# Gated convolution, pooling and feed-forward layer over prompt and sample columns

A Trainium2 kernel in Tile, and a series of changes to it. Each change is traced through the code, then its result is given.

The kernel runs one layer over 2128 columns in three blocks of 708, 708 and 712 columns, the sample columns riding at the end of block 2. Each fp32 operand of `gemm` is split into a high and a low F32R part, and `gemm` adds three matmuls per 128-row slice and column range into a `ps` tile in PSUM. The work is a list of `units` (matmuls followed by a post, mostly on Scalar and Vector) and of generator `tasks` (norms, convolutions, activations), which `drip`, `flush` and `force` interleave by the time model `Pace`, so that one fixed code order results under `tc.manual_schedule()`. Activations share 52 slots of tag "s", weights pass through `raw`, `wh` and `wl`, sample state and small operands lie in `mpool`, and four `ps` slots serve PE. Semaphores are generated from the tile accesses, and a slot is handed on when all accesses of the tile that held it are over.

## The inputs

The reference program's inputs, by name, type and shape:

~~~text
x_prompt: float32 [1, 2048, 1024]
x_sample: float32 [8, 8, 1024]
state_conv: float32 [1, 8, 30, 1024]
state_pool: float32 [1, 8, 15, 1024]
state_ffn: float32 [1, 8, 2, 5632]
meta_tokens: float32 [16, 1024]
norm1_g: float32 [1, 1024]
w_in: float32 [1, 1024, 5120]
conv_dw: float32 [1, 31, 1024]
conv_b: float32 [1, 1024]
ln_g: float32 [1, 1024]
ln_b: float32 [1, 1024]
w_conv_out: float32 [1, 1024, 1024]
w_pool: float32 [1, 4, 256, 256]
pool_scale: float32 [1, 1024]
w_out: float32 [1, 1024, 1024]
norm2_g: float32 [1, 1024]
w_up: float32 [1, 1024, 5632]
ffn_dw: float32 [1, 3, 5632]
w_down: float32 [1, 2816, 1024]
final_g: float32 [1024]
~~~

## The kernel

This version passes the check below.

~~~python
import sys
from contextlib import ExitStack
import concourse.bass as bass
import concourse.tile as tile
from concourse import mybir
from concourse._compat import with_exitstack
F32 = mybir.dt.float32
F32R = mybir.dt.float32r
I32 = mybir.dt.int32
AF = mybir.ActivationFunctionType
ALU = mybir.AluOpType
P = 128
D = 1024
KC = D // P
F = 2816
FC = F // P
CW = 31
HC = CW - 1
WINS = (2, 4, 8, 16)
HP = 15
NS = 8
TS = 8
NSAMP = NS * TS
N_META = 16
SEQ = 2048
NP_ALL = N_META + SEQ
EPS = 1e-6
MAGIC = float(0x5F3759DF)
NBLK = 3
SBLK = 2
TOT = NP_ALL + NSAMP
_W = TOT // NBLK // 4 * 4
WIDTHS = [_W + 4 * (i >= NBLK - (TOT - NBLK * _W) // 4) for i in range(NBLK)]
assert sum(WIDTHS) == TOT and all(w % 4 == 0 for w in WIDTHS)
COL0 = [sum(WIDTHS[:i]) for i in range(NBLK)]
NPB = [w - (NSAMP if i == SBLK else 0) for i, w in enumerate(WIDTHS)]
WMAX = max(WIDTHS)
O_N1, O_N2, O_FG, O_CB, O_LG, O_LB, O_PS, O_DW = 0, 8, 16, 24, 32, 40, 48, 56
O_FD = O_DW + KC * CW
O_IC = O_FD + 2 * FC * 3
O_ID = O_IC + 4 * 16
NCST = O_ID + P
S_SLOTS = 52
S_COLS = max(HC + WMAX, WMAX + 2)
W_BUFS = 4
RAW_BUFS = 2
F_GROUPS = (6, 6, 5, 5)
LEAD = 4
SURE = 2
MARGIN = 1.0
LATE = 110.0
AHEAD = 4
RESERVE = 3
SLACK = 0.0
OWN = 2
POOL_ORDER = (1, 0, 3, 2)
BOTH, FIRST, SECOND = (0, 1), (0,), (1,)
SPLIT = (FIRST, SECOND)
class Pace:
    def __init__(self):
        self.free = dict(pe=0.0, dve=0.0, act=0.0, pool=0.0, dma=0.0)
        self.log = {}
        self.ring = {}
    @staticmethod
    def span(ap):
        return ap.offset, ap.offset + 1 + sum((n - 1) * s for s, n in ap.ap[1:])
    def over(self, ap):
        lo, hi = self.span(ap)
        return [v for (a, b), v in self.log.get(ap.tensor.name, {}).items() if a < hi and lo < b]
    def ready(self, ap, eng=None):
        return max((v[0][0] + (LATE if v[0][1] != eng else 0.0) for v in self.over(ap)), default=0.0)
    def put(self, eng, cost, outs, ins, late=0.0):
        t = self.free[eng]
        for ap in ins:
            t = max(t, self.ready(ap, eng))
        for ap in outs:
            t = max([t] + [e + (LATE if who != eng else 0.0) for v in self.over(ap) for e, who in v])
        self.free[eng] = t + cost * (MARGIN if eng == "dve" else 1.0)
        for k, aps in enumerate((outs, ins)):
            for ap in aps:
                v = self.log.setdefault(ap.tensor.name, {}).setdefault(self.span(ap), [(0.0, ""), (0.0, "")])
                v[k] = max(v[k], (self.free[eng] + late, eng))
    def alloc(self, tag, bufs, ap):
        ring = self.ring.setdefault(tag, [])
        if len(ring) >= bufs:
            old = self.log.get(ring[-bufs], {})
            end = max((max(v) for v in old.values()), default=(0.0, ""))
            self.log.setdefault(ap.tensor.name, {})[self.span(ap)] = [end, (0.0, "")]
        ring.append(ap.tensor.name)
        return ap
class Unit:
    def __init__(self, w, mm, post, needs, wait):
        self.w, self.mm, self.post, self.needs, self.wait = w, mm, post, needs, wait
        self.joined = False
class Task:
    def __init__(self, name, gen):
        self.name, self.gen, self.done, self.cond, self.start, self.after = name, gen, False, None, 0, ()
@with_exitstack
def trunk(ctx: ExitStack, tc: tile.TileContext, A, O):
    nc = tc.nc
    cpool = ctx.enter_context(tc.tile_pool(name="cpool", bufs=1))
    spool = ctx.enter_context(tc.tile_pool(name="spool", bufs=S_SLOTS))
    wpool = ctx.enter_context(tc.tile_pool(name="wpool", bufs=W_BUFS))
    mpool = ctx.enter_context(tc.tile_pool(name="mpool", bufs=2))
    ppool = ctx.enter_context(tc.tile_pool(name="ppool", bufs=4, space=bass.MemoryType.PSUM))
    pace = Pace()
    uid = [0]
    def nm(s):
        uid[0] += 1
        return f"{s}_{uid[0]}"
    def S(cols, dt=F32, what="s"):
        assert cols <= S_COLS
        t = spool.tile([P, cols], dt, tag="s", name=nm(what))
        held.append(t)
        return t
    held = []
    def room(k):
        def ok():
            held[:] = [t for t in held if sys.getrefcount(t) > 3]
            return len(held) + k <= S_SLOTS - RESERVE
        if not ok():
            yield "room", ok
    def PSUM():
        return pace.alloc("ps", 4, ppool.tile([P, 2, 512], F32, tag="ps", name=nm("ps")))
    def size(ap):
        n = 1
        for d in ap.shape[1:]:
            n *= d
        return n
    def tt(out, a, b, op):
        nc.vector.tensor_tensor(out=out, in0=a, in1=b, op=op)
        pace.put("dve", size(out) / 0.96 + 68, [out], [a, b])
    def stt(out, a, s, b, op0, op1):
        nc.vector.scalar_tensor_tensor(out=out, in0=a, scalar=s, in1=b, op0=op0, op1=op1)
        pace.put("dve", size(out) / 0.96 + (68 if isinstance(s, float) else 129), [out], [a, b])
    def ts(out, a, s1, s2, op0, op1=None):
        if op1 is None:
            nc.vector.tensor_scalar(out=out, in0=a, scalar1=s1, scalar2=None, op0=op0)
        else:
            nc.vector.tensor_scalar(out=out, in0=a, scalar1=s1, scalar2=s2, op0=op0, op1=op1)
        pace.put("dve", size(out) / 1.92 + 130, [out], [a])
    def act(out, a, func, **kw):
        nc.scalar.activation(out, a, func, **kw)
        ptr = sum(not isinstance(v, float) for v in kw.values())
        pace.put("act", size(out) / 1.2 + 93 + 93 * ptr + 51 * (a.space == bass.MemoryType.PSUM), [out], [a])
    def pcopy(out, a):
        nc.gpsimd.tensor_copy(out, a)
        pace.put("pool", 220.0, [out], [a])
    def load(out, src):
        nc.sync.dma_start(out=out, in_=src)
        pace.put("dma", size(out) * P * 4 / 340.0, [out], [], late=2000.0)
    def store(dst, src):
        nc.sync.dma_start(out=dst, in_=src)
        pace.put("dma", size(src) * P * 4 / 340.0, [], [src], late=2000.0)
    def mm(out, lhsT, rhs, start, stop, rate=1.0):
        nc.tensor.matmul(out, lhsT=lhsT, rhs=rhs, start=start, stop=stop)
        pace.put("pe", size(out) * rate / 2.4 + 2.5, [out], [lhsT, rhs])
    def split(src, hi, lo):
        act(hi, src, AF.Copy)
        tt(lo, src, hi.bitcast(F32), ALU.subtract)
    cst = cpool.tile([P, NCST], F32, tag="cst", name="cst")
    half = cpool.tile([P, O_FD - O_LG], F32, tag="half", name="half")
    ones = cpool.tile([P, P], F32, tag="ones", name="ones")
    ahist = cpool.tile([P, KC, HC], F32, tag="ahist", name="ahist")
    phist = cpool.tile([P, KC, HP], F32, tag="phist", name="phist")
    hhist = [cpool.tile([P, KC, 2], F32R, tag=f"hhist{i}", name=f"hhist{i}") for i in range(2)]
    uhist = cpool.tile([P, 2 * FC, 2], F32, tag="uhist", name="uhist")
    def col(o):
        return cst[:, o : o + 1]
    def hcol(o):
        return half[:, o - O_LG : o - O_LG + 1]
    def hw(b):
        return WIDTHS[b] // 2
    def cols(b, ts_):
        return ts_[0] * hw(b), (ts_[-1] + 1) * hw(b)
    def sb(ap, b, ts_):
        c0, c1 = cols(b, ts_)
        return ap[:, c0:c1].rearrange("p (a c) -> p a c", a=len(ts_))
    def ps_of(ps, b, ts_, off=0):
        return ps[:, : len(ts_), off : off + hw(b)]
    R = {}
    wq = []
    wsplits = {}
    wstate = {"load": 0, "split": 0, "done": 0}
    def w_loads():
        while wstate["load"] < min(len(wq), wstate["done"] + RAW_BUFS):
            src, n = wq[wstate["load"]][:2]
            raw = pace.alloc("raw", RAW_BUFS, wpool.tile([P, n], F32, tag="raw", name=nm("raw"), bufs=RAW_BUFS))
            load(raw, src)
            wq[wstate["load"]].append(raw)
            wstate["load"] += 1
    def w_split(i):
        while len(wq[i]) < 3:
            yield "cond", lambda: len(wq[i]) > 2
        n, raw = wq[i][1], wq[i][2]
        wh = pace.alloc("wh", W_BUFS, wpool.tile([P, n], F32R, tag="wh", name=nm("wh")))
        wl = pace.alloc("wl", W_BUFS, wpool.tile([P, n], F32R, tag="wl", name=nm("wl")))
        wq[i].append((wh, wl))
        yield "at", max(pace.ready(wh), pace.ready(raw))
        act(wh, raw, AF.Copy)
        yield at(wh)
        tt(wl, raw, wh.bitcast(F32), ALU.subtract)
        wstate["done"] += 1
        w_loads()
    def w_start(first):
        w_loads()
        while wstate["split"] < min(len(wq), first + LEAD):
            j = wstate["split"]
            wsplits[j] = Task(("w", j), w_split(j))
            wstate["split"] += 1
    def w_ahead(i, first):
        w_start(first)
        for j in sorted(wsplits):
            if j > min(i + SURE, first + LEAD - 1):
                break
            t = wsplits.pop(j)
            while not t.done:
                step(t, True)
    def gemm(ps, w, pairs, rng, woff=0):
        wh, wl = w
        last = len(pairs) - 1
        for k, (xh, xl) in enumerate(pairs):
            w0 = woff + k * P
            for i, (c0, c1) in enumerate(rng):
                o = ps[:, i, : c1 - c0]
                mm(o, wl[:, w0 : w0 + P], xh[:, c0:c1], k == 0, False)
                mm(o, wh[:, w0 : w0 + P], xl[:, c0:c1], False, False)
                mm(o, wh[:, w0 : w0 + P], xh[:, c0:c1], False, k == last)
            yield
    def rng(b, ts_, halo=0):
        h = hw(b)
        return [(t * h, (t + 1) * h + halo) for t in ts_]
    def at(ap):
        return "at", pace.ready(ap)
    def rsums(acc, n):
        ps = PSUM()
        k = 1 if n <= 512 else 2
        for t in range(k):
            mm(ps[:, t, : n // k], ones, acc[:, t * (n // k) : (t + 1) * (n // k)], True, True, 4.0)
        return ps[:, :k, : n // k]
    def rstd_of(src, n):
        acc = yield from sumsq(src, n)
        yield at(acc)
        halves = 1 if n <= 512 else 2
        h = n // halves
        at_ = [(t, c) for t in range(halves) for c in [*range(0, h - P + 1, P)] + [h - P] * (h % P > 0)]
        k = len(at_)
        ps = PSUM()
        for j, (t, c) in enumerate(at_):
            mm(ps[:, 0, j : j + 1], acc[:, t * h + c : t * h + c + P], ones[:, :1], True, True, 64.0)
        del acc
        yield at(ps)
        w = mpool.tile([P, 3, 8], F32, tag="rs", name=nm("rs"), bufs=3)
        v, r, t2 = (w[:, i, :k] for i in range(3))
        ts(v, ps[:, 0, :k], EPS, None, ALU.add)
        ts(r.bitcast(I32), v.bitcast(I32), 1, None, ALU.logical_shift_right)
        ts(r.bitcast(I32), r.bitcast(I32), -1.0, MAGIC, ALU.mult, ALU.add)
        for _ in range(3):
            tt(t2, r, r, ALU.mult)
            stt(t2, t2, -0.5, v, ALU.mult, ALU.mult)
            stt(r, t2, 1.5, r, ALU.add, ALU.mult)
        for j, (t, c) in enumerate(at_):
            mm(ps[:, t, c : c + P], w[:, 1, j : j + 1].to_broadcast([P, P]), cst[:, O_ID : O_ID + P], True, True, 4.0)
        yield at(ps)
        yield from room(1)
        out = S(n)
        act(out.rearrange("p (a c) -> p a c", a=halves), ps[:, :halves, :h], AF.Copy)
        yield at(out)
        return out
    def sumsq(src, n):
        acc, prev = None, None
        for c in range(KC):
            s = yield from src(c)
            yield from room(2 if acc is None else 1)
            q = S(n)
            act(q, s, AF.Square)
            del s
            if prev is not None:
                yield at(q)
                if acc is None:
                    acc = S(n)
                    tt(acc, prev, q, ALU.add)
                else:
                    tt(acc, acc, q, ALU.add)
            prev = q
        return acc
    def x_load(b, c, c0=0, c1=None):
        c1 = WIDTHS[b] if c1 is None else c1
        x = S(c1 - c0)
        load(x, A["x"][c, :, COL0[b] + c0 : COL0[b] + c1])
        return x
    def staggered(first):
        prev = None
        for c in range(KC + 1):
            cur = None
            if c < KC:
                cur = first(c)
                if not isinstance(cur, tuple):
                    cur = yield from cur
            if prev:
                x, hi, lo = prev
                yield at(hi)
                tt(lo, x, hi.bitcast(F32), ALU.subtract)
                del x, hi, lo
            prev = cur
            yield
    def norm1_first(ts_):
        c0, c1 = cols(0, ts_)
        xs = [x_load(0, c, c0, c1) for c in range(KC)]
        yield at(xs[0])
        def src(c):
            yield
            return xs[c]
        r = yield from rstd_of(src, c1 - c0)
        if ts_[0] == 0:
            R["h", 0] = [(S(WIDTHS[0], F32R), S(WIDTHS[0], F32R)) for _ in range(KC)]
        def first(c):
            stt(xs[c], xs[c], col(O_N1 + c), r, ALU.mult, ALU.mult)
            act(R["h", 0][c][0][:, c0:c1], xs[c], AF.Copy)
            return xs[c], *(x[:, c0:c1] for x in R["h", 0][c])
        yield from staggered(first)
    def norm1_rstd(b):
        W = WIDTHS[b]
        yield from room(3)
        xs = [x_load(b, c) for c in range(2)]
        def src(c):
            x = xs.pop(0)
            if c + 2 < KC:
                xs.append(x_load(b, c + 2))
            yield at(x)
            return x
        R["rstd1", b] = yield from rstd_of(src, W)
    def h_make(b, last):
        while ("rstd1", b) not in R:
            yield "cond", lambda: ("rstd1", b) in R
        W, r = WIDTHS[b], R["rstd1", b]
        xs = []
        h = []
        R["h", b] = h
        def first(c):
            while len(xs) + c < min(c + AHEAD, KC):
                yield from room(1)
                xs.append(x_load(b, len(xs) + c))
            x = xs.pop(0)
            yield at(x)
            stt(x, x, col(O_N1 + c), r, ALU.mult, ALU.mult)
            yield from room(2)
            hi, lo = S(W, F32R), S(W, F32R)
            act(hi, x, AF.Copy)
            h.append((hi, lo))
            return x, hi, lo
        yield from staggered(first)
        if last:
            del R["rstd1", b]
    def past(b, key, c, rows, src, bufs):
        if NPB[b] == WIDTHS[b]:
            return None
        def pre():
            t = mpool.tile([P, NS, rows + TS], F32, tag=key, name=nm(key), bufs=bufs)
            load(t, A[src][c])
            R[key, c] = t
        return pre
    def gate_post(b, c, ts_, ps):
        if ts_[0] == 0:
            R["t", b, c] = S(WIDTHS[b])
        act(sb(R["t", b, c], b, ts_), ps_of(ps, b, ts_), AF.Tanh, scale=0.5)
        yield
    def value_post(b, c, ts_, ps):
        n, h, t = NPB[b], hw(b), R["t", b, c]
        if ts_[0] == 0:
            a = S(HC + n)
            pcopy(a[:, :HC], ahist[:, c, :])
            R["a", b, c] = [a, None, 0]
        a = R["a", b, c][0]
        if n == WIDTHS[b]:
            stt(sb(a[:, HC:], b, ts_), sb(t, b, ts_), 1.0, ps_of(ps, b, ts_), ALU.add, ALU.mult)
        else:
            s = R["sa", c]
            stt(a[:, HC : HC + h], t[:, :h], 1.0, ps[:, 0, :h], ALU.add, ALU.mult)
            stt(a[:, HC + h : HC + n], t[:, h:n], 1.0, ps[:, 1, : n - h], ALU.add, ALU.mult)
            new = t[:, n:].rearrange("p (a c) -> p a c", a=NS)
            stt(new, new, 1.0, ps[:, 1, n - h : h].rearrange("p (a c) -> p a c", a=NS), ALU.add, ALU.mult)
            ts(s[:, :, HC:], new, 0.5, None, ALU.mult)
            store(O["conv_s"][c], s)
            R["a", b, c][1] = 1
        if ts_[-1] == 1:
            pcopy(ahist[:, c, :], a[:, n : n + HC])
            R["a", b, c][2] = 1
            del R["t", b, c]
        yield
    def sample_conv(c):
        ok = lambda: R.get(("a", SBLK, c), (0, 0, 0))[1]
        while not ok():
            yield "cond", ok
        s = R.pop(("sa", c))
        o = mpool.tile([P, NS, TS], F32, tag="sc", name=nm("sc"), bufs=KC)
        k = CW - 1
        act(o, s[:, :, k : k + TS], AF.Identity, scale=col(O_DW + c * CW + k), bias=col(O_CB + c))
        odd = mpool.tile([P, NS, TS], F32, tag="sc2", name=nm("sc2"), bufs=1)
        ts(odd, s[:, :, 1 : 1 + TS], col(O_DW + c * CW + 1), None, ALU.mult)
        yield at(o)
        for k in [0, *range(2, CW - 1)]:
            acc = odd if k % 2 else o
            stt(acc, s[:, :, k : k + TS], col(O_DW + c * CW + k), acc, ALU.mult, ALU.add)
            if k % 2:
                yield
        tt(o, o, odd, ALU.add)
        R["sc", c] = o
    def conv_pair(b, c):
        n = NPB[b]
        both = []
        for cc in (c, c + 1):
            ok = lambda cc=cc: R.get(("a", b, cc), (0, 0, 0))[2] and (n == WIDTHS[b] or ("sc", cc) in R)
            while not ok():
                yield "cond", ok
        yield from room(2)
        for cc in (c, c + 1):
            a = R.pop(("a", b, cc))[0]
            cv = S(WIDTHS[b])
            R["cv", b, cc] = cv
            both.append((cc, a, cv))
            k = CW - 1
            act(cv[:, :n], a[:, k : k + n], AF.Identity, scale=hcol(O_DW + cc * CW + k), bias=col(O_CB + cc))
            if n != WIDTHS[b]:
                act(cv[:, n:].rearrange("p (a c) -> p a c", a=NS), R.pop(("sc", cc)), AF.Copy)
            yield at(cv)
        for k in range(CW - 1):
            for cc, a, cv in both:
                stt(cv[:, :n], a[:, k : k + n], hcol(O_DW + cc * CW + k), cv[:, :n], ALU.mult, ALU.add)
                yield
    def conv_norm(b):
        W = WIDTHS[b]
        def sums(c):
            if c % 2 == 0:
                yield from conv_pair(b, c)
            yield
            return R["cv", b, c]
        acc = None
        for c in range(KC):
            cv = yield from sums(c)
            if c == 1:
                yield from room(1)
                acc = S(W)
                tt(acc, R["cv", b, 0], cv, ALU.add)
            elif c:
                tt(acc, acc, cv, ALU.add)
        yield at(acc)
        ps = rsums(acc, W)
        del acc
        yield at(ps)
        yield from room(1)
        mu = S(W)
        act(mu.rearrange("p (a c) -> p a c", a=2), ps, AF.Copy)
        def src(c):
            if c == 0:
                yield at(mu)
            cv = R["cv", b, c]
            tt(cv, cv, mu, ALU.subtract)
            yield
            return cv
        R["rstd", b] = yield from rstd_of(src, W)
    def silu(b):
        while ("rstd", b) not in R:
            yield "cond", lambda: ("rstd", b) in R
        W, r = WIDTHS[b], R.pop(("rstd", b))
        R["s", b] = []
        stage = {}
        for c in range(KC + 2):
            if c < KC:
                yield from room(3)
                cv = R.pop(("cv", b, c))
                tt(cv, cv, r, ALU.mult)
                t = S(W)
                act(t, cv, AF.Tanh, scale=hcol(O_LG + c), bias=hcol(O_LB + c))
                act(cv, cv, AF.Identity, scale=hcol(O_LG + c), bias=hcol(O_LB + c))
                stage[c] = (cv, t)
                del cv, t
            if 0 < c <= KC:
                cv, t = stage.pop(c - 1)
                yield at(cv)
                stt(t, t, 1.0, cv, ALU.add, ALU.mult)
                hi, lo = S(W, F32R), S(W, F32R)
                act(hi, t, AF.Copy)
                stage[c - 1] = (t, hi, lo)
                del cv, t, hi, lo
            if c > 1:
                t, hi, lo = stage.pop(c - 2)
                yield at(hi)
                tt(lo, t, hi.bitcast(F32), ALU.subtract)
                R["s", b].append((hi, lo))
                del t, hi, lo
            yield
    def pool_post(b, c, ps):
        W, h, n = WIDTHS[b], hw(b), NPB[b]
        samp = n != W
        g = c // 2
        u = S(HP + n)
        pcopy(u[:, :HP], phist[:, c, :])
        if samp:
            us = R.pop(("su", c))
            act(u[:, HP : HP + h], ps[:, 0, :h], AF.Copy)
            act(u[:, HP + h : HP + n], ps[:, 1, : n - h], AF.Copy)
            act(us[:, :, HP:], ps[:, 1, n - h : h].rearrange("p (a c) -> p a c", a=NS), AF.Copy)
            store(O["pool_s"][c], us)
        else:
            act(sb(u[:, HP:], b, BOTH), ps_of(ps, b, BOTH), AF.Copy)
        pcopy(phist[:, c, :], u[:, n : n + HP])
        yield at(u)
        def window(u):
            cur, step, L = u, 1, u.shape[-1]
            while step < WINS[g]:
                if len(u.shape) == 2:
                    nxt = S(L)
                else:
                    nxt = mpool.tile(list(u.shape), F32, tag="pu2", name=nm("uw"), bufs=2)
                lo = 2 * step - 1
                tt(nxt[..., lo:L], cur[..., lo:L], cur[..., lo - step : L - step], ALU.add)
                cur, step = nxt, 2 * step
            return cur
        cur = window(u)
        pf = S(W)
        inv = 1.0 / WINS[g]
        stt(pf[:, :n], cur[:, HP : HP + n], inv, u[:, HP : HP + n], ALU.mult, ALU.subtract)
        if samp:
            cs = window(us)
            o = pf[:, n:].rearrange("p (a c) -> p a c", a=NS)
            stt(o, cs[:, :, HP:], inv, us[:, :, HP:], ALU.mult, ALU.subtract)
        if b == 0:
            e = mpool.tile([P, 16], F32, tag="e", name=nm("e"), bufs=2)
            tt(e, cur[:, HP : HP + 16], cst[:, O_IC + 16 * g : O_IC + 16 * g + 16], ALU.mult)
            tt(pf[:, :16], e, u[:, HP : HP + 16], ALU.subtract)
        hi, lo = S(W, F32R), S(W, F32R)
        act(hi, pf, AF.Copy)
        yield at(hi)
        tt(lo, pf, hi.bitcast(F32), ALU.subtract)
        R["p", b, c] = (hi, lo)
    def wp_post(b, c, ps):
        q = S(WIDTHS[b])
        act(sb(q, b, BOTH), ps_of(ps, b, BOTH), AF.Copy, scale=hcol(O_PS + c))
        R["pb", b, c] = q
        yield
    def gb_post(b, c, ps):
        t = S(WIDTHS[b])
        act(sb(t, b, BOTH), ps_of(ps, b, BOTH), AF.Tanh, scale=0.5)
        yield at(t)
        q = R["pb", b, c]
        stt(q, t, 1.0, q, ALU.add, ALU.mult)
    def ga_post(b, c, ps):
        t = S(WIDTHS[b])
        act(sb(t, b, BOTH), ps_of(ps, b, BOTH), AF.Tanh, scale=0.5)
        R["ta", b, c] = t
        yield
    def co_post(b, c, ps):
        W = WIDTHS[b]
        t, q = R.pop(("ta", b, c)), R.pop(("pb", b, c))
        stt(sb(t, b, BOTH), sb(t, b, BOTH), 1.0, ps_of(ps, b, BOTH), ALU.add, ALU.mult)
        stt(q, t, 0.5, q, ALU.mult, ALU.add)
        hi, lo = S(W, F32R), S(W, F32R)
        act(hi, q, AF.Copy)
        yield at(hi)
        tt(lo, q, hi.bitcast(F32), ALU.subtract)
        R.setdefault(("m", b), []).append((hi, lo))
    def x_again(b):
        for c in range(KC):
            R["x1", b, c] = x_load(b, c)
        yield
    def add_post(b, c, ts_, ps, key):
        x = R["x1", b, c]
        tt(sb(x, b, ts_), sb(x, b, ts_), ps_of(ps, b, ts_), ALU.add)
        if key:
            for t in ts_:
                R[key, b, t] = c + 1
        yield
    def x_part(b, ts_, key):
        c0, c1 = cols(b, ts_)
        def src(c):
            ok = lambda: all(R.get((key, b, t), 0) > c for t in ts_)
            while not ok():
                yield "cond", ok
            x = R["x1", b, c][:, c0:c1]
            yield at(x)
            return x
        return src
    def norm2(b, ts_):
        W, n = WIDTHS[b], NPB[b]
        c0, c1 = cols(b, ts_)
        r = yield from rstd_of(x_part(b, ts_, "x1n"), c1 - c0)
        if ts_[0] == 0:
            R["h2", b] = []
        def first(c):
            yield from room(3)
            t = S(c1 - c0)
            stt(t, R["x1", b, c][:, c0:c1], col(O_N2 + c), r, ALU.mult, ALU.mult)
            if ts_[0] == 0:
                pair = S(W + 2, F32R), S(W + 2, F32R)
                for i in range(2):
                    pcopy(pair[i][:, :2], hhist[i][:, c, :])
                R["h2", b].append(pair)
            hi, lo = (x[:, 2 + c0 : 2 + c1] for x in R["h2", b][c])
            act(hi, t, AF.Copy)
            return t, hi, lo
        yield from staggered(first)
        if ts_[-1] == 1 and b + 1 < NBLK:
            for c in range(KC):
                for i in range(2):
                    pcopy(hhist[i][:, c, :], R["h2", b][c][i][:, n : n + 2])
    def up_conv(b, m, ts_, ps, t):
        W, h, n = WIDTHS[b], hw(b), NPB[b]
        w = [col(O_FD + 3 * m + k) for k in range(3)]
        o = sb(t, b, ts_)
        act(o, ps_of(ps, b, ts_, 2), AF.Copy, scale=w[2])
        samp = n != W and ts_[-1] == 1
        if samp:
            us = R.pop(("sf", m))
            new = ps[:, len(ts_) - 1, 2 + n - h : 2 + h].rearrange("p (a c) -> p a c", a=NS)
            act(us[:, :, 2:], new, AF.Copy)
        yield at(t)
        stt(o, ps_of(ps, b, ts_, 1), w[1], o, ALU.mult, ALU.add)
        stt(o, ps_of(ps, b, ts_, 0), w[0], o, ALU.mult, ALU.add)
        if samp:
            o = t[:, n:].rearrange("p (a c) -> p a c", a=NS)
            ts(o, us[:, :, 2:], w[2], None, ALU.mult)
            stt(o, us[:, :, 1 : 1 + TS], w[1], o, ALU.mult, ALU.add)
            stt(o, us[:, :, 0:TS], w[0], o, ALU.mult, ALU.add)
            store(O["ffn_s"][m], us)
        if b == NBLK - 1 and ts_[-1] == 1:
            act(uhist[:, m, :], ps[:, len(ts_) - 1, n - h : 2 + n - h], AF.Copy)
    def v_post(b, f, ts_, ps):
        if ts_[0] == 0:
            R["v", b, f] = S(WIDTHS[b])
        yield from up_conv(b, f, ts_, ps, R["v", b, f])
    def g_post(b, f, ts_, ps):
        if ts_[0] == 0:
            R["g", b, f] = S(WIDTHS[b])
            R["f", b, f] = S(WIDTHS[b], F32R), S(WIDTHS[b], F32R)
        t, v = R["g", b, f], R["v", b, f]
        yield from up_conv(b, FC + f, ts_, ps, t)
        c0, c1 = cols(b, ts_)
        t, v = t[:, c0:c1], v[:, c0:c1]
        act(t, t, AF.Gelu_apprx_tanh)
        yield at(t)
        tt(v, v, t, ALU.mult)
        hi, lo = (x[:, c0:c1] for x in R["f", b, f])
        act(hi, v, AF.Copy)
        yield at(hi)
        tt(lo, v, hi.bitcast(F32), ALU.subtract)
        if ts_[-1] == 1:
            del R["v", b, f], R["g", b, f]
    def final(b, ts_):
        c0, c1 = cols(b, ts_)
        r = yield from rstd_of(x_part(b, ts_, "x2n"), c1 - c0)
        for c in range(KC):
            x = R["x1", b, c][:, c0:c1]
            stt(x, x, col(O_FG + c), r, ALU.mult, ALU.mult)
            store(O["y"][c, :, COL0[b] + c0 : COL0[b] + c1], x)
            if ts_[-1] == 1:
                del R["x1", b, c]
            yield
    units = []
    tasks = {}
    order = []
    mark = {}
    def W(src):
        wq.append([src, src.shape[1]])
        return len(wq) - 1
    def join(first):
        for u in units[first + 1 :]:
            u.joined = True
    def add_task(name, gen, start=0, after=()):
        tasks[name] = t = Task(name, gen)
        t.start, t.after = start, after
        order.append(t)
    def std_unit(w, pairs, b, ts_, post, needs=(), wait=False, halo=0, pre=None, drop=None):
        box = []
        def mmf(w):
            if pre:
                pre()
            ps = PSUM()
            box.append(ps)
            yield from gemm(ps, w, pairs(), rng(b, ts_, halo))
            if drop:
                del R[drop]
        def after():
            ps = box.pop()
            yield at(ps)
            yield from post(ps)
        units.append(Unit(w, mmf, after, needs, wait))
    def gate(b, c, w, nd, ts_=BOTH):
        std_unit(w, lambda: R["h", b], b, ts_, lambda ps: gate_post(b, c, ts_, ps), nd)
    def value(b, c, w, nd, ts_=BOTH, drop=False):
        std_unit(
            w, lambda: R["h", b], b, ts_, lambda ps: value_post(b, c, ts_, ps), nd,
            pre=past(b, "sa", c, HC, "st_conv", 3), drop=("h", b) if drop else None,
        )
    def w_gate(c):
        return W(A["w_in"][KC + c])
    def w_value(c):
        return W(A["w_in"][c])
    def G_first(own):
        halves = [(("h1", 0, FIRST),), (("h1", 0, SECOND),)]
        ws = [w_gate(0), w_value(0), w_gate(1)]
        for ts_, nd in zip(SPLIT, halves):
            i = len(units)
            gate(0, 0, ws[0], nd, ts_)
            value(0, 0, ws[1], nd, ts_)
            gate(0, 1, ws[2], nd, ts_)
            join(i)
        n0, n1 = halves[1], (("h1", 1),)
        value(0, 1, w_value(1), n0)
        for c in range(2, KC):
            both = c >= own
            w = w_gate(c)
            gate(0, c, w, n0)
            if both:
                gate(1, c, w, n1)
            w = w_value(c)
            value(0, c, w, n0)
            if both:
                value(1, c, w, n1)
        for c in range(own):
            gate(1, c, w_gate(c), n1)
            value(1, c, w_value(c), n1, drop=c == own - 1)
    def G(b, nd):
        i = len(units)
        gate(b, 0, w_gate(0), nd)
        value(b, 0, w_value(0), nd)
        gate(b, 1, w_gate(1), nd)
        join(i)
        value(b, 1, w_value(1), nd)
        for c in range(2, KC):
            gate(b, c, w_gate(c), nd)
            value(b, c, w_value(c), nd, drop=c == KC - 1)
    def in_unit(b, part, c, post, nd, pre=None, drop=None):
        std_unit(
            W(A["w_in"][part * KC + c]), lambda: R["h", b], b, BOTH, lambda ps: post(b, c, ps), nd, pre=pre, drop=drop
        )
    def PG(b, nd, ga):
        def zp(c):
            in_unit(b, 2, c, pool_post, nd, past(b, "su", c, HP, "st_pool", 3))
        def wp(g):
            box = []
            def mmf(w):
                for d in range(2):
                    ps = PSUM()
                    box.append(ps)
                    yield from gemm(ps, w, [R["p", b, 2 * g + k] for k in range(2)], rng(b, BOTH), d * 2 * P)
                for k in range(2):
                    del R["p", b, 2 * g + k]
            def post():
                for d in range(2):
                    yield from wp_post(b, 2 * g + d, box.pop(0))
            units.append(Unit(W(A["w_pool"][g]), mmf, post, nd, True))
        i = len(units)
        order_ = POOL_ORDER
        zs = [c for g in order_ for c in (2 * g, 2 * g + 1)]
        for k in range(3):
            zp(zs[k])
        if b:
            join(i)
        zp(zs[3])
        for k, g in enumerate(order_):
            if k == 2:
                mark["mid", b] = len(units)
            if 0 < k < 3:
                zp(zs[2 * k + 2])
                zp(zs[2 * k + 3])
            elif k and ga:
                in_unit(b, 3, 0, ga_post, nd)
                in_unit(b, 3, 1, ga_post, nd)
            wp(g)
            for c in (2 * g, 2 * g + 1):
                in_unit(b, 4, c, gb_post, nd)
        if ga:
            for c in range(2, KC):
                in_unit(b, 3, c, ga_post, nd, drop=("h", b) if c == KC - 1 else None)
    def C(b, nd, ga):
        mark["C", b] = len(units)
        for c in range(KC):
            if ga:
                in_unit(b, 3, c, ga_post, nd, drop=("h", b) if c == KC - 1 else None)
            std_unit(
                W(A["w_co"][c]), lambda: R["s", b], b, BOTH, lambda ps, c=c: co_post(b, c, ps), (("s", b),),
                drop=("s", b) if c == KC - 1 else None,
            )
            if not ga and c == 2:
                join(mark["C", b])
    def WO(b, parts):
        mark["WO", b] = len(units)
        for ts_ in parts:
            for c in range(KC):
                std_unit(
                    W(A["w_out"][c]), lambda: R["m", b], b, ts_,
                    lambda ps, c=c, ts_=ts_: add_post(b, c, ts_, ps, "x1n"), (("x", b),), wait=c == 0,
                    drop=("m", b) if ts_ == parts[-1] and c == KC - 1 else None,
                )
    def up(b, m, w, nd, ts_=BOTH):
        f = m % FC
        std_unit(
            w, lambda: R["h2", b], b, ts_, lambda ps: (g_post if m >= FC else v_post)(b, f, ts_, ps), nd, halo=2,
            pre=past(b, "sf", m, 2, "st_ffn", 3) if ts_[-1] == 1 else None,
            drop=("h2", b) if m == 2 * FC - 1 and ts_[-1] == 1 else None,
        )
    def w_up(m):
        return W(A["w_up"][m])
    def DN(b, f0, f1, parts=(BOTH,)):
        for ts_ in parts:
            for c in range(KC):
                def after(ps, c=c, ts_=ts_):
                    yield from add_post(b, c, ts_, ps, "x2n" if f1 == FC else None)
                    if c == KC - 1 and ts_[-1] == 1:
                        for f in range(f0, f1):
                            del R["f", b, f]
                std_unit(
                    W(A["w_dn"][c][:, f0 * P : f1 * P]), lambda: [R["f", b, f] for f in range(f0, f1)],
                    b, ts_, after, (), c == 0,
                )
    def FF(b, parts, last_parts):
        ws = [w_up(0), w_up(FC), w_up(1)]
        for ts_ in parts:
            i = len(units)
            for m, w in zip((0, FC, 1), ws):
                up(b, m, w, (("h2", b, ts_),), ts_)
            join(i)
        nd = (("h2", b, parts[-1]),)
        f0, pend = 0, None
        for gs in F_GROUPS:
            for f in range(f0, f0 + gs):
                if f > 1:
                    up(b, f, w_up(f), nd)
                if f:
                    up(b, FC + f, w_up(FC + f), nd)
                if f == f0 and pend:
                    DN(b, *pend)
                    pend = None
            pend = (f0, f0 + gs)
            f0 += gs
        mark["up_end", b] = len(units)
        DN(b, *pend, last_parts)
    G_first(OWN)
    PG(0, (("h1", 0, SECOND),), True)
    parts = {0: SPLIT, NBLK - 1: SPLIT}
    for b in range(NBLK):
        if b:
            PG(b, (("h1b", b),), False)
        C(b, (("h1b", b),), b > 0)
        WO(b, parts.get(b, (BOTH,)))
        if 0 < b < NBLK - 1:
            mark["G", b + 1] = len(units)
            G(b + 1, (("h1", b + 1),))
        FF(b, parts.get(b, (BOTH,)), SPLIT if b == NBLK - 1 else (BOTH,))
    add_task(("h1", 0, FIRST), norm1_first(FIRST))
    add_task(("h1", 0, SECOND), norm1_first(SECOND))
    for b in range(NBLK):
        if b + 1 < NBLK:
            add_task(("r1", b + 1), norm1_rstd(b + 1), mark["WO", b] if b else 0)
            add_task(("h1", b + 1), h_make(b + 1, False), mark["WO", b] if b else 0, [("r1", b + 1)])
        if b == 0:
            add_task(("cv", 0), conv_norm(0))
        add_task(("s", b), silu(b), mark["mid", b] if b else mark["C", 0] - 2, [("cv", b)])
        add_task(("x", b), x_again(b), mark["WO", b])
        for ts_ in parts.get(b, (BOTH,)):
            add_task(("h2", b, ts_), norm2(b, ts_))
        for ts_ in SPLIT if b == NBLK - 1 else (BOTH,):
            add_task(("y", b, ts_), final(b, ts_))
        if b + 1 < NBLK:
            add_task(("h1b", b + 1), h_make(b + 1, True), mark["up_end", b], [("r1", b + 1)])
            if b + 1 == SBLK:
                for c in range(KC):
                    add_task(("sc", c), sample_conv(c))
            add_task(("cv", b + 1), conv_norm(b + 1), after=[("sc", c) for c in range(KC)] if b + 1 == SBLK else ())
    now = {"i": 0}
    def step(t, force=False):
        if not force and t.cond is not None and t.cond[0] != "at" and not t.cond[1]():
            return False
        t.cond = None
        try:
            y = next(t.gen)
        except StopIteration:
            t.done = True
            return True
        t.cond = y
        if force and y is not None and y[0] == "cond" and not y[1]():
            raise RuntimeError(f"{t.name} can't be forced")
        return True
    posts = []
    def wait(t):
        return t.cond[1] if t.cond is not None and t.cond[0] == "at" else 0.0
    def under_way():
        posts[:] = [t for t in posts if not t.done]
        for j in [j for j in wsplits if wsplits[j].done]:
            del wsplits[j]
        return posts + [wsplits[j] for j in sorted(wsplits)] + [t for t in order if not t.done and t.start <= now["i"]]
    def force(name):
        t = tasks[name]
        for other in t.after:
            force(other)
        free = pace.free
        while not t.done:
            if wait(t) <= free["dve"]:
                step(t, True)
                continue
            live = [o for o in under_way() if o is not t]
            if any(wait(o) <= free["dve"] and step(o) for o in live):
                continue
            o = min([t] + [o for o in live if free["dve"] < wait(o)], key=wait)
            free["dve"] = wait(o)
            step(o, o is t)
    def flush(keep):
        while len(posts) > keep:
            t = posts.pop(0)
            while not t.done:
                step(t, True)
    def drip():
        free = pace.free
        while free["dve"] < free["pe"] - SLACK:
            live = under_way() if free["act"] < free["pe"] else posts + [wsplits[j] for j in sorted(wsplits)]
            live = [t for t in live if not t.done]
            if any(wait(t) <= free["dve"] and step(t) for t in live):
                continue
            soon = [t for t in live if free["dve"] < wait(t) < free["pe"] - SLACK]
            if not soon:
                break
            t = min(soon, key=wait)
            free["dve"] = wait(t)
            step(t)
    with tc.manual_schedule():
        nc.gpsimd.memset(ones, 1.0 / D)
        w_start(0)
        step(tasks["h1", 0, FIRST], True)
        load(cst, A["cst"])
        step(tasks["h1", 0, SECOND], True)
        act(half, cst[:, O_LG:O_FD], AF.Copy, scale=0.5)
        nc.gpsimd.memset(ahist, 0.0)
        nc.gpsimd.memset(phist, 0.0)
        for i in range(2):
            nc.gpsimd.memset(hhist[i].bitcast(F32), 0.0)
        oldest = [u.w for u in units]
        for i in reversed(range(len(units) - 1)):
            oldest[i] = min(oldest[i], oldest[i + 1])
        i = 0
        while i < len(units):
            now["i"] = i
            e = i + 1
            while e < len(units) and units[e].joined:
                e += 1
            group = units[i:e]
            needs = [name for u in group for name in u.needs]
            flush(0 if group[0].wait or any(not tasks[name].done for name in needs) else 1)
            if i == 0:
                force(needs[0])
            w_ahead(max(u.w for u in group), oldest[i])
            for name in needs:
                force(name)
            turns = [u.mm(wq[u.w][3]) for u in group]
            while turns:
                turns = [t for t in turns if next(t, turns) is not turns]
            for u in group:
                posts.append(Task("post", u.post()))
            drip()
            i = e
        flush(0)
        for t in order:
            force(t.name)
        o = S(KC * HC).rearrange("p (a c) -> p a c", a=KC)
        act(o, ahist, AF.Copy, scale=0.5)
        store(O["conv_p"], o)
        store(O["pool_p"], phist)
        store(O["ffn_p"], uhist)
_OUTS = {
    "y": (KC, P, TOT),
    "conv_p": (P, KC, HC),
    "pool_p": (P, KC, HP),
    "ffn_p": (P, 2 * FC, 2),
    "conv_s": (KC, P, NS, HC + TS),
    "pool_s": (KC, P, NS, HP + TS),
    "ffn_s": (2 * FC, P, NS, 2 + TS),
}
def kernel(**inputs):
    import numpy as np
    import concourse.bacc as bacc
    from concourse.bass_utils import run_bass_kernel_spmd
    I = {k: np.asarray(v) for k, v in inputs.items()}
    def cols(v):
        return v.reshape(-1, P).T
    def wtiles(w):
        k, n = w.shape
        return np.ascontiguousarray(w.reshape(k // P, P, n // P, P).transpose(2, 1, 0, 3)).reshape(n // P, P, k)
    def state(s, new):
        b, r, c = s.shape
        out = np.zeros((c // P, P, b, r + new), s.dtype)
        out[:, :, :, :r] = s.transpose(2, 0, 1).reshape(c // P, P, b, r)
        return out
    prompt = np.concatenate([I["meta_tokens"], I["x_prompt"][0]], axis=0)
    samp = I["x_sample"].reshape(NSAMP, D)
    cut = sum(NPB[: SBLK + 1])
    x = np.concatenate([prompt[:cut], samp, prompt[cut:]], axis=0)
    icnt = np.zeros((4, 16), np.float32)
    for g, w in enumerate(WINS):
        icnt[g] = np.float32(1.0) / np.minimum(np.arange(16) + 1, w).astype(np.float32)
    cst = np.concatenate(
        [
            cols(I["norm1_g"][0]), cols(I["norm2_g"][0]), cols(I["final_g"]), cols(I["conv_b"][0]),
            cols(I["ln_g"][0]), cols(I["ln_b"][0]), cols(I["pool_scale"][0]),
            I["conv_dw"][0].reshape(CW, KC, P).transpose(2, 1, 0).reshape(P, KC * CW),
            I["ffn_dw"][0].reshape(3, 2 * FC, P).transpose(2, 1, 0).reshape(P, 2 * FC * 3),
            np.broadcast_to(icnt.reshape(1, 64), (P, 64)),
            np.eye(P, dtype=np.float32),
        ],
        axis=1,
    )
    arrays = {
        "x": x.T.reshape(KC, P, TOT),
        "cst": cst,
        "w_in": wtiles(I["w_in"][0]),
        "w_co": wtiles(I["w_conv_out"][0]),
        "w_out": wtiles(I["w_out"][0]),
        "w_up": wtiles(I["w_up"][0]),
        "w_dn": wtiles(I["w_down"][0]),
        "w_pool": I["w_pool"][0].reshape(4, 2, P, 2, P).transpose(0, 2, 3, 1, 4).reshape(4, P, 4 * P),
        "st_conv": state(I["state_conv"][0], TS),
        "st_pool": state(I["state_pool"][0], TS),
        "st_ffn": state(I["state_ffn"][0], TS),
    }
    arrays = {k: np.ascontiguousarray(v) for k, v in arrays.items()}
    nc = bacc.Bacc("TRN2", target_bir_lowering=False, num_devices=1)
    A = {k: nc.dram_tensor(f"in_{k}", v.shape, mybir.dt.from_np(v.dtype), kind="ExternalInput").ap() for k, v in arrays.items()}
    O = {k: nc.dram_tensor(f"out_{k}", s, F32, kind="ExternalOutput").ap() for k, s in _OUTS.items()}
    with tile.TileContext(nc) as tc:
        trunk(tc, A, O)
    r = run_bass_kernel_spmd(nc, [{f"in_{k}": v for k, v in arrays.items()}], core_ids=[0])
    o = {k: np.asarray(r.results[0][f"out_{k}"]).reshape(s) for k, s in _OUTS.items()}
    y = o["y"].reshape(D, TOT).T
    yp = np.concatenate([y[N_META:cut], y[cut + NSAMP :]], axis=0)[None]
    ys = y[cut : cut + NSAMP].reshape(NS, TS, D)
    def tail_p(t):
        p, c, r_ = t.shape
        return np.ascontiguousarray(t.transpose(2, 1, 0)).reshape(1, 1, r_, c * p)
    def tail_s(t, rows):
        c, p, b, r_ = t.shape
        return np.ascontiguousarray(t[:, :, :, r_ - rows :].transpose(2, 3, 0, 1)).reshape(1, b, rows, c * p)
    return (
        np.ascontiguousarray(yp), np.ascontiguousarray(ys),
        tail_p(o["conv_p"]), tail_p(o["pool_p"]), tail_p(o["ffn_p"]),
        tail_s(o["conv_s"], HC), tail_s(o["pool_s"], HP), tail_s(o["ffn_s"], 2),
    )
~~~

## The check

Each version is built for the chip and then run in the instruction-level simulator with its race detector on. The run must end, and the outputs must be finite and agree with the reference within bounds. A version can fail by a data race (a PSUM bank conflict among them), a semaphore race, a deadlock, NaN or inf, wrong values, a read of memory that it has not written, or a refusal by the build. The simulator fills memory that was never written with NaN and refuses most reads of bytes that still belong to an earlier tile. Tile gives a tile its slot at its first write; tiles of one tag take their slots in the order in which the code first writes them, while other ready work may be reordered; a deadlock over slots is found when the kernel is built.

## Change 1, to the kernel above

~~~diff
--- before.py
+++ after.py
@@ -751,20 +751,19 @@
                     yield from wp_post(b, 2 * g + d, box.pop(0))
             units.append(Unit(W(A["w_pool"][g]), mmf, post, nd, True))
         i = len(units)
-        order_ = POOL_ORDER
-        zs = [c for g in order_ for c in (2 * g, 2 * g + 1)]
-        for k in range(3):
-            zp(zs[k])
+        zp(0)
+        zp(1)
+        zp(2)
         if b:
             join(i)
-        zp(zs[3])
-        for k, g in enumerate(order_):
-            if k == 2:
+        zp(3)
+        for g in range(4):
+            if g == 2:
                 mark["mid", b] = len(units)
-            if 0 < k < 3:
-                zp(zs[2 * k + 2])
-                zp(zs[2 * k + 3])
-            elif k and ga:
+            if 0 < g < 3:
+                zp(2 * g + 2)
+                zp(2 * g + 3)
+            elif g and ga:
                 in_unit(b, 3, 0, ga_post, nd)
                 in_unit(b, 3, 1, ga_post, nd)
             wp(g)
~~~

The change drops POOL_ORDER from PG, so that the pooling groups run as 0, 1, 2, 3 in every block. Two things are to be checked: whether the tiles that pool_post takes without room, up to the four of the 16-wide window, stay within the S_SLOTS slots in the new order, and whether each wp(g) finds R["p", b, 2 * g] and R["p", b, 2 * g + 1] already written.

`pool_post` takes `u`, the window tiles, `pf`, `hi` and `lo` by `S`. In `window` each add reads `cur` and writes `nxt`, then `cur, step = nxt, 2 * step`, so the four tiles of the 16-wide window follow one another. At once it needs `u`, `cur`, `nxt`, then `u`, `cur`, `pf`, then `pf`, `hi`, `lo`: three slots in any group order. At `zp(7)` of block 0 there are 16 tiles of `R["h", 0]`, one `rstd1`, at most 12 for cv 0 (eight `cv`, `mu`, three in `sumsq`), ten for block 1's `a` tiles with one pair begun, four `pb`, six `p` and these three. That is 52, which is `S_SLOTS`. In blocks 1 and 2, where `x1` and `silu` tiles may join in place of those ten, units of each kind stand at the same places as before, and each `pool_post` still needs three slots and leaves two. So the posts ask at every unit for what they ask in the kernel above, and the tasks beside them ask by `room`.

`zp(0)` to `zp(3)` precede `wp(0)`, `zp(4)` and `zp(5)` precede `wp(1)`, `zp(6)` and `zp(7)` precede `wp(2)`. The `wp` unit has `wait` True, so `flush(0 ...)` finishes every earlier post, and `pool_post` ends by setting `R["p", b, c]`. Each `wp(g)` finds both pairs.

Verdict: it passes the check.

Result: the version passed the check.

## Change 2, to the kernel above

~~~diff
--- before.py
+++ after.py
@@ -48,11 +48,11 @@
 LEAD = 4
 SURE = 2
 MARGIN = 1.0
-LATE = 110.0
+LATE = 100.0
 AHEAD = 4
 RESERVE = 3
 SLACK = 0.0
-OWN = 2
+OWN = 3
 POOL_ORDER = (1, 0, 3, 2)
 BOTH, FIRST, SECOND = (0, 1), (0,), (1,)
 SPLIT = (FIRST, SECOND)
@@ -396,7 +396,7 @@
         o = mpool.tile([P, NS, TS], F32, tag="sc", name=nm("sc"), bufs=KC)
         k = CW - 1
         act(o, s[:, :, k : k + TS], AF.Identity, scale=col(O_DW + c * CW + k), bias=col(O_CB + c))
-        odd = mpool.tile([P, NS, TS], F32, tag="sc2", name=nm("sc2"), bufs=1)
+        odd = mpool.tile([P, NS, TS], F32, tag="sc2", name=nm("sc2"), bufs=2)
         ts(odd, s[:, :, 1 : 1 + TS], col(O_DW + c * CW + 1), None, ALU.mult)
         yield at(o)
         for k in [0, *range(2, CW - 1)]:
~~~

The change lowers LATE to 100.0, raises OWN to 3, and gives the sc2 tile in sample_conv two buffers. Two things are to be checked: whether value(0, c) still updates ahist before value(1, c) reads it and R["h", 1] outlives its last reader, and whether the pools, with the second sc2 slot added, still fit in a partition of SBUF.

With `OWN = 3`, `G_first` issues value(0, c) before value(1, c) for channels 3 to 7, and its tail issues value(1, 0), value(1, 1) and value(1, 2) after all of block 0. `posts` is taken in unit order, and `value_post` does its work in one step, so block 0's `pcopy(ahist[:, c, :], ...)` comes ahead of block 1's read. The last reader of `R["h", 1]` is value(1, 2), and `drop=c == own - 1` deletes it there. This place holds.

Tiles are padded to 32 bytes per partition. `cpool` takes 6048 bytes, `spool` 52 x 2976 = 154752, `wpool` (4 + 4 + 2) x 4096 = 40960, together 201760. The Trainium skill's SBUF page leaves 224 - 16 = 208 KiB after the descriptor scratch, 212992 bytes, so `mpool`, opened last in SBUF, has at most 11232. Its tags ask rs 288, sa 3648, su 2208, sf 960, sc 2048, sc2 512, pu2 1472 and e 128: 11264 bytes. That is at least 32 bytes too many, and the pool cannot be placed.

Verdict: the build refuses it.

Result: the version was refused by the build.

~~~text
ValueError: Not enough space for pool "mpool" with 11 kb per partition, max_allocated=0 in MemoryType.SB. There was 10.8125 kb per partition left
  Pool allocated at kernel.py:104
  line 1029, in kernel: trunk(tc, A, O)
~~~

## Change 3, to the kernel above

~~~diff
--- before.py
+++ after.py
@@ -27,7 +27,7 @@
 EPS = 1e-6
 MAGIC = float(0x5F3759DF)
 NBLK = 3
-SBLK = 2
+SBLK = 1
 TOT = NP_ALL + NSAMP
 _W = TOT // NBLK // 4 * 4
 WIDTHS = [_W + 4 * (i >= NBLK - (TOT - NBLK * _W) // 4) for i in range(NBLK)]
~~~

The change sets SBLK to 1, so that the sample columns ride in the middle block and not in the last. Two things are to be checked: whether every reader of an sa tile, in sample_conv and in the conv_s store, is issued before a later value(1, c) load needs its slot among three, and whether NPB, cut and the uhist columns still separate prompt from sample.

`NPB` becomes 708, 644, 712 and `cut` 1352, which is `COL0[1]` + 644; uhist is filled in block 2, which ends in prompt columns. Channels 2, 3 and 4 take the three sa slots, and the first load to need a used one, value(1, 5), comes after the fault below.

sc2 has one slot, and `sample_conv` pauses at `yield at(o)` between writing `odd` and the closing `tt(o, o, odd, ALU.add)`. In `G_first`, ("cv", 0) stands ahead of these tasks in `order`. The 60 `stt` of a `conv_pair` never wait, about 52 us, while PE passes a channel's four units in 29 us. So value_post(1, 2) and value_post(1, 3) are done when the next pair reaches `yield at(cv)`.

There `drip` steps sample_conv(2), which writes `odd` and waits for `o`, then sample_conv(3), whose `ts(odd, ...)` needs the slot. Only channel 2's later Vector reads free it, and Vector, a strict FIFO by the Trainium skill's PSUM page, holds them behind that `ts`. The `tt(wl, ...)` behind it keep both raw slots, unread results all four `ps` slots.

Verdict: it deadlocks.

Result: the version deadlocked.

~~~text
DeadlockException: Deadlock detected!
Tile raw_184_1350 (needed by I-1351, InstDMACopy from kernel.py::150) is waiting for a slot of tag 'raw' of pool 'wpool' (bufs=2); all of that tag's slots are held by raw_162_1084, raw_170_1215.
Tile sc2_183_1347 (needed by I-1348, InstTensorScalarPtr from kernel.py::138) is waiting for a slot of tag 'sc2' of pool 'mpool' (bufs=1); all of that tag's slots are held by sc2_181_1343.
Tile ps_195_1548 (needed by I-1549, InstMatmult from kernel.py::156) is waiting for a slot of tag 'ps' of pool 'ppool' (bufs=4); all of that tag's slots are held by ps_175_1285, ps_186_1359, ps_188_1420, ps_193_1488.
If the tiles on a line above must be live at the same time, raise bufs= for their tag or give some of them another tag.
  line 1028, in kernel: with tile.TileContext(nc) as tc:
~~~

## Change 4, on top of change 1

~~~diff
--- before.py
+++ after.py
@@ -27,7 +27,7 @@
 EPS = 1e-6
 MAGIC = float(0x5F3759DF)
 NBLK = 3
-SBLK = 2
+SBLK = 1
 TOT = NP_ALL + NSAMP
 _W = TOT // NBLK // 4 * 4
 WIDTHS = [_W + 4 * (i >= NBLK - (TOT - NBLK * _W) // 4) for i in range(NBLK)]
@@ -42,18 +42,17 @@
 NCST = O_ID + P
 S_SLOTS = 52
 S_COLS = max(HC + WMAX, WMAX + 2)
-W_BUFS = 4
+W_BUFS = 3
 RAW_BUFS = 2
 F_GROUPS = (6, 6, 5, 5)
-LEAD = 4
-SURE = 2
+LEAD = 3
+SURE = 1
 MARGIN = 1.0
-LATE = 110.0
+LATE = 100.0
 AHEAD = 4
 RESERVE = 3
 SLACK = 0.0
-OWN = 2
-POOL_ORDER = (1, 0, 3, 2)
+OWN = 3
 BOTH, FIRST, SECOND = (0, 1), (0,), (1,)
 SPLIT = (FIRST, SECOND)
 class Pace:
@@ -250,7 +249,7 @@
             mm(ps[:, 0, j : j + 1], acc[:, t * h + c : t * h + c + P], ones[:, :1], True, True, 64.0)
         del acc
         yield at(ps)
-        w = mpool.tile([P, 3, 8], F32, tag="rs", name=nm("rs"), bufs=3)
+        w = mpool.tile([P, 3, 8], F32, tag="rs", name=nm("rs"), bufs=4)
         v, r, t2 = (w[:, i, :k] for i in range(3))
         ts(v, ps[:, 0, :k], EPS, None, ALU.add)
         ts(r.bitcast(I32), v.bitcast(I32), 1, None, ALU.logical_shift_right)
@@ -375,59 +374,45 @@
         if n == WIDTHS[b]:
             stt(sb(a[:, HC:], b, ts_), sb(t, b, ts_), 1.0, ps_of(ps, b, ts_), ALU.add, ALU.mult)
         else:
-            s = R["sa", c]
+            s = R.pop(("sa", c))
             stt(a[:, HC : HC + h], t[:, :h], 1.0, ps[:, 0, :h], ALU.add, ALU.mult)
             stt(a[:, HC + h : HC + n], t[:, h:n], 1.0, ps[:, 1, : n - h], ALU.add, ALU.mult)
             new = t[:, n:].rearrange("p (a c) -> p a c", a=NS)
             stt(new, new, 1.0, ps[:, 1, n - h : h].rearrange("p (a c) -> p a c", a=NS), ALU.add, ALU.mult)
             ts(s[:, :, HC:], new, 0.5, None, ALU.mult)
             store(O["conv_s"][c], s)
-            R["a", b, c][1] = 1
+            R["a", b, c][1] = s
         if ts_[-1] == 1:
             pcopy(ahist[:, c, :], a[:, n : n + HC])
             R["a", b, c][2] = 1
             del R["t", b, c]
         yield
-    def sample_conv(c):
-        ok = lambda: R.get(("a", SBLK, c), (0, 0, 0))[1]
-        while not ok():
-            yield "cond", ok
-        s = R.pop(("sa", c))
-        o = mpool.tile([P, NS, TS], F32, tag="sc", name=nm("sc"), bufs=KC)
-        k = CW - 1
-        act(o, s[:, :, k : k + TS], AF.Identity, scale=col(O_DW + c * CW + k), bias=col(O_CB + c))
-        odd = mpool.tile([P, NS, TS], F32, tag="sc2", name=nm("sc2"), bufs=1)
-        ts(odd, s[:, :, 1 : 1 + TS], col(O_DW + c * CW + 1), None, ALU.mult)
-        yield at(o)
-        for k in [0, *range(2, CW - 1)]:
-            acc = odd if k % 2 else o
-            stt(acc, s[:, :, k : k + TS], col(O_DW + c * CW + k), acc, ALU.mult, ALU.add)
-            if k % 2:
-                yield
-        tt(o, o, odd, ALU.add)
-        R["sc", c] = o
     def conv_pair(b, c):
         n = NPB[b]
         both = []
         for cc in (c, c + 1):
-            ok = lambda cc=cc: R.get(("a", b, cc), (0, 0, 0))[2] and (n == WIDTHS[b] or ("sc", cc) in R)
-            while not ok():
-                yield "cond", ok
+            while R.get(("a", b, cc), (0, 0, 0))[2] == 0:
+                yield "cond", lambda cc=cc: R.get(("a", b, cc), (0, 0, 0))[2]
         yield from room(2)
         for cc in (c, c + 1):
-            a = R.pop(("a", b, cc))[0]
+            a, s, _ = R.pop(("a", b, cc))
             cv = S(WIDTHS[b])
             R["cv", b, cc] = cv
-            both.append((cc, a, cv))
+            both.append((cc, a, s, cv))
             k = CW - 1
             act(cv[:, :n], a[:, k : k + n], AF.Identity, scale=hcol(O_DW + cc * CW + k), bias=col(O_CB + cc))
-            if n != WIDTHS[b]:
-                act(cv[:, n:].rearrange("p (a c) -> p a c", a=NS), R.pop(("sc", cc)), AF.Copy)
+            if s is not None:
+                o = cv[:, n:].rearrange("p (a c) -> p a c", a=NS)
+                act(o, s[:, :, k : k + TS], AF.Identity, scale=col(O_DW + cc * CW + k), bias=col(O_CB + cc))
             yield at(cv)
         for k in range(CW - 1):
-            for cc, a, cv in both:
+            for cc, a, s, cv in both:
                 stt(cv[:, :n], a[:, k : k + n], hcol(O_DW + cc * CW + k), cv[:, :n], ALU.mult, ALU.add)
                 yield
+            for cc, a, s, cv in both:
+                if s is not None:
+                    o = cv[:, n:].rearrange("p (a c) -> p a c", a=NS)
+                    stt(o, s[:, :, k : k + TS], col(O_DW + cc * CW + k), o, ALU.mult, ALU.add)
     def conv_norm(b):
         W = WIDTHS[b]
         def sums(c):
@@ -690,7 +675,7 @@
     def value(b, c, w, nd, ts_=BOTH, drop=False):
         std_unit(
             w, lambda: R["h", b], b, ts_, lambda ps: value_post(b, c, ts_, ps), nd,
-            pre=past(b, "sa", c, HC, "st_conv", 3), drop=("h", b) if drop else None,
+            pre=past(b, "sa", c, HC, "st_conv", 8), drop=("h", b) if drop else None,
         )
     def w_gate(c):
         return W(A["w_in"][KC + c])
@@ -796,7 +781,7 @@
         f = m % FC
         std_unit(
             w, lambda: R["h2", b], b, ts_, lambda ps: (g_post if m >= FC else v_post)(b, f, ts_, ps), nd, halo=2,
-            pre=past(b, "sf", m, 2, "st_ffn", 3) if ts_[-1] == 1 else None,
+            pre=past(b, "sf", m, 2, "st_ffn", 4) if ts_[-1] == 1 else None,
             drop=("h2", b) if m == 2 * FC - 1 and ts_[-1] == 1 else None,
         )
     def w_up(m):
@@ -863,10 +848,7 @@
             add_task(("y", b, ts_), final(b, ts_))
         if b + 1 < NBLK:
             add_task(("h1b", b + 1), h_make(b + 1, True), mark["up_end", b], [("r1", b + 1)])
-            if b + 1 == SBLK:
-                for c in range(KC):
-                    add_task(("sc", c), sample_conv(c))
-            add_task(("cv", b + 1), conv_norm(b + 1), after=[("sc", c) for c in range(KC)] if b + 1 == SBLK else ())
+            add_task(("cv", b + 1), conv_norm(b + 1))
     now = {"i": 0}
     def step(t, force=False):
         if not force and t.cond is not None and t.cond[0] != "at" and not t.cond[1]():
@@ -912,8 +894,7 @@
     def drip():
         free = pace.free
         while free["dve"] < free["pe"] - SLACK:
-            live = under_way() if free["act"] < free["pe"] else posts + [wsplits[j] for j in sorted(wsplits)]
-            live = [t for t in live if not t.done]
+            live = under_way()
             if any(wait(t) <= free["dve"] and step(t) for t in live):
                 continue
             soon = [t for t in live if free["dve"] < wait(t) < free["pe"] - SLACK]
@@ -960,7 +941,7 @@
         flush(0)
         for t in order:
             force(t.name)
-        o = S(KC * HC).rearrange("p (a c) -> p a c", a=KC)
+        o = mpool.tile([P, KC, HC], F32, tag="aho", name="aho", bufs=1)
         act(o, ahist, AF.Copy, scale=0.5)
         store(O["conv_p"], o)
         store(O["pool_p"], phist)
~~~

The change moves the samples to the middle block, folds their convolution into conv_pair, resizes several buffers and cuts W_BUFS and LEAD to 3. Two things are to be checked: whether joined groups of three units find all their wh and wl tiles within three slots, and whether conv_pair reads each sa tile after value_post has filled it and before its slot is reused.

`w_start` begins split j only while j < first + 3, where first is `oldest[i]`, the smallest weight index that any unit from i on uses. Tile j takes the slot of tile j - 3, which is below `oldest[i]`, so all matmuls on it are already issued. A joined group uses three consecutive indices, the same three for both halves in `G_first` and `FF`, so its largest is first + 2. `w_ahead` forces up to `min(i + SURE, first + LEAD - 1)`, which for such a group is first + 2: three `wh`, three `wl`, three slots each. `w_loads` keeps two raw tiles beyond `done`, so each forced split finds its raw.

Only block 1 carries samples, so eight channels load eight sa tiles into eight slots and none is reused. `value_post` fills `s[:, :, HC:]`, sets entry 1 to `s`, and in the same step sets entry 2, for which `conv_pair` waits. In the other blocks entry 1 is None and the sample lines are skipped. `mpool` grows by 5152 bytes, and `wpool` gives back two tiles of 4096. `OWN = 3` keeps `R["h", 1]` until value(1, 2); before that drop the "s" tiles are at most 32 `h`, one `rstd1`, seven `a` of block 1, eleven of cv 0 with a pair in work and one `t`, which is 52.

Verdict: it passes the check.

Result: the version passed the check.

## Change 5, to the kernel above

~~~diff
--- before.py
+++ after.py
@@ -48,11 +48,11 @@
 LEAD = 4
 SURE = 2
 MARGIN = 1.0
-LATE = 110.0
+LATE = 100.0
 AHEAD = 4
 RESERVE = 3
 SLACK = 0.0
-OWN = 2
+OWN = 3
 POOL_ORDER = (1, 0, 3, 2)
 BOTH, FIRST, SECOND = (0, 1), (0,), (1,)
 SPLIT = (FIRST, SECOND)
@@ -736,7 +736,7 @@
         )
     def PG(b, nd, ga):
         def zp(c):
-            in_unit(b, 2, c, pool_post, nd, past(b, "su", c, HP, "st_pool", 3))
+            in_unit(b, 2, c, pool_post, nd, past(b, "su", c, HP, "st_pool", 2))
         def wp(g):
             box = []
             def mmf(w):
~~~

The change lowers LATE to 100.0, raises OWN to 3, and gives the su state tile two buffers where it had three. Two things are to be checked: whether the live "s" tiles stay within S_SLOTS under the new unit order in G_first, and whether every su reader, the pool_s store included, is issued before a load that needs its slot, also within joined zp units.

`OWN = 3` moves gate(1, 2) and value(1, 2) behind channel 7. Before the last gemm there drops `R["h", 1]`, the live "s" tiles are at most 32 of the two `h`, one `rstd1`, seven `a` of block 1, ten `a` and `cv` of block 0 with a pair in work, one `acc` and one `t`: 52, which `S_SLOTS` holds.

`past` loads su only in block 2. In PG(2), `join(i)` makes the first three `zp` one group, channels 2, 3 and 0. `turns` takes each unit's first step in turn, and each starts with `pre()`, so three su loads go to `nc.sync` before any post of the group exists. Channels 2 and 3 take both slots; channel 0's load waits for channel 2's tile. That tile is read in `pool_post`, among others by `store(O["pool_s"][c], us)` on `nc.sync`, behind the waiting load. By the Trainium skill's DMA page a wait is held on the issuing sequencer. The load waits for the slot, the slot for the store, the store behind the load. Work behind the stuck queue leaves `ps` tiles unread until all four are held, and PE stops too.

Verdict: it deadlocks.

Result: the version deadlocked.

~~~text
DeadlockException: Deadlock detected!
Tile su_2064_18631 (needed by I-18632, InstDMACopy from kernel.py::150) is waiting for a slot of tag 'su' of pool 'mpool' (bufs=2); all of that tag's slots are held by su_2060_18613, su_2062_18622.
Tile ps_2108_18938 (needed by I-18939, InstMatmult from kernel.py::156) is waiting for a slot of tag 'ps' of pool 'ppool' (bufs=4); all of that tag's slots are held by ps_2065_18633, ps_2067_18769, ps_2091_18834, ps_2107_18925.
If the tiles on a line above must be live at the same time, raise bufs= for their tag or give some of them another tag.
  line 1028, in kernel: with tile.TileContext(nc) as tc:
~~~
